# A change to a kernel

A Trainium2 kernel in raw Bass. Each change is traced through the code before it is run; then its result is given, and at the end why.

## The inputs

From the reference program:

~~~python
D_MODEL = 1024
BATCH = 1
SEQ = 256
DEPTH = 2
N_MIXERS = 3
RET_HEADS = 4
RET_QK_DIM = D_MODEL // RET_HEADS
RET_V_DIM = 2 * D_MODEL // RET_HEADS
RET_CHUNK = 256
S5_WIDTH = D_MODEL
S5_GROUP = 16
S5_GROUPS = S5_WIDTH // S5_GROUP
S5_STATE = 64
S5_CHUNK = 1024
S5_DT_MIN = 1e-3
S5_DT_MAX = 1e-1
MOBA_HEADS = 8
MOBA_HEAD_DIM = D_MODEL // MOBA_HEADS
MOBA_BLOCK = 256
MOBA_TOPK = 3
MOBA_Q_CHUNK = 32
D_FF = 3584
N_EXPERTS = 8
TOP_K = 2
MOE_BLOCK = 256
NORM_EPS = 1e-6
NEG_INF = -1e30
kernel_name = 'hybrid_retention_s5_moba_moe_trunk'
~~~

The reference program's inputs, by name, type and shape:

~~~text
x: float32 [1, 256, 1024]
norm_mix: float32 [2, 1024]
norm_ffn: float32 [2, 1024]
norm_final: float32 [1024]
ret_w_in: float32 [1, 1024, 6144]
ret_gn: float32 [1, 2048]
ret_w_out: float32 [1, 2048, 1024]
s5_w_in: float32 [1, 1024, 1024]
s5_a_re: float32 [1, 64, 64]
s5_a_im: float32 [1, 64, 64]
s5_log_step: float32 [1, 64]
s5_b_re: float32 [1, 64, 64, 16]
s5_b_im: float32 [1, 64, 64, 16]
s5_c_re: float32 [1, 64, 16, 64]
s5_c_im: float32 [1, 64, 16, 64]
s5_d: float32 [1, 1024]
s5_w_out: float32 [1, 1024, 2048]
moba_w_in: float32 [0, 1024, 3072]
moba_w_out: float32 [0, 1024, 1024]
ffn_w_gate: float32 [1, 1024, 3584]
ffn_w_up: float32 [1, 1024, 3584]
ffn_w_down: float32 [1, 3584, 1024]
moe_router: float32 [1, 1024, 8]
moe_w_gate: float32 [1, 8, 1024, 3584]
moe_w_up: float32 [1, 8, 1024, 3584]
moe_w_down: float32 [1, 8, 3584, 1024]
~~~

## The kernel

This version passes the check below. Parts that the changes do not touch are left out, as marked.

~~~python
import math
from contextlib import ExitStack
import numpy as np
import concourse.bass as bass
from concourse import mybir
F32 = mybir.dt.float32
F32R = mybir.dt.float32r
I32 = mybir.dt.int32
ALU = mybir.AluOpType
ACT = mybir.ActivationFunctionType
AX_X = mybir.AxisListType.X
P = 128
D = 1024
SEQ = 256
TT = SEQ // P
KT = D // P
EPS = 1e-6
HEADS = 4
# ... lines 19 to 23 left out
FRAME = 64
FRAMES = SEQ // STEP // FRAME
QUARTERS = 4
QPAIRS = PAIRS // QUARTERS
# ... lines 28 to 31 left out
STEPS = FF // FC
FT = FC // P
EXPERTS = 8
SLOTS = P
UNIT = 2048
RAW = 6
SPLIT = 3
AHEAD = 3
FFN_UNITS = 6 * STEPS
RET_U0 = 0
RET_UNITS = 8 * HEADS
FFN_U0 = RET_U0 + RET_UNITS
# ... lines 44 to 46 left out
MOE_U0 = S5_U0 + S5_IN_UNITS + S5_OUT_UNITS
SPARE = 4
SPARE_U0 = MOE_U0 + RAW + AHEAD
C_IDENT = 0
C_EVEN = C_IDENT + P
C_ODD = C_EVEN + 1
C_EPS = C_ODD + 1
C_ZERO = C_EPS + 1
C_FIRST = C_IDENT + P + 8
C_DECAY = C_FIRST
# ... lines 57 to 63 stand in the diff
PI_3 = TWO_PI - PI_1 - PI_2
ROUND = 1.5 * 2 ** 23
PI_F32 = 3.1415925
def constants():
    c = np.zeros((P, C_COLS), np.float32)
    key = np.arange(P)[:, None].astype(np.float64)
    query = np.arange(SEQ)[None, :].astype(np.float64)
    for h in range(HEADS):
        log_gamma = np.log1p(-np.exp2(-5.0 - h))
        decay = np.where(query >= key, np.exp(log_gamma * np.maximum(query - key, 0)), 0)
        c[:, C_DECAY + h * SEQ:C_DECAY + (h + 1) * SEQ] = decay * DK ** -0.5
    c[:, C_IDENT:C_IDENT + P] = np.eye(P)
    c[:, C_IOTA:C_IOTA + P] = np.arange(P)[None, :]
    c[:, C_TRI:C_TRI + P] = np.arange(P)[:, None] < np.arange(P)[None, :]
    c[:, C_ONES:C_ONES + P] = 1
# ... lines 79 to 84 stand in the diff
def ffn_first(s):
    return 0 if s == 0 else 6 * s - 2
def is_first(e):
    return e is None or isinstance(e, int) and e == 0
# ... lines 89 to 92 left out
def trunk(nc, A, consts, out):
    with ExitStack() as ctx:
        def sem(name):
            return ctx.enter_context(nc.semaphore(name))
        base = 16512
        def place(name, shape, dt, offset):
            return nc.alloc_sbuf_tensor_at(name, [P, *shape], dt, offset=base + offset)
# ... lines 100 to 107 stand in the diff
        xt_hi = place("x_transposed_hi", [KT, SEQ], F32R, H_OFF + 16384)
        xt_lo = place("x_transposed_lo", [KT, SEQ], F32R, H_OFF + 24576)
        K_OFF = H_OFF + 32768
        cos_t = place("cos_table", [QUARTERS, QPAIRS * FRAME], F32, K_OFF)
        sin_t = place("sin_table", [QUARTERS, QPAIRS * FRAME], F32, K_OFF + 8192)
        bb = [[place("b_rows_re", [PAIRS, 2 * GROUP_W], F32, K_OFF + 16384),
               place("b_rows_im", [PAIRS, 2 * GROUP_W], F32, K_OFF + 20480)],
              [place("ab_rows_re", [PAIRS, 2 * GROUP_W], F32, K_OFF + 24576),
               place("ab_rows_im", [PAIRS, 2 * GROUP_W], F32, 98304 + 4 * C_DECAY)]]
        W_OFF = K_OFF + 28672
        ht_hi = [place(f"act_transposed_hi{b}", [TT, FT, P], F32R, W_OFF + 4096 * b) for b in range(2)]
        ht_lo = [place(f"act_transposed_lo{b}", [TT, FT, P], F32R, W_OFF + 8192 + 4096 * b) for b in range(2)]
# ... lines 120 to 153 left out
        scan_tmp = place("scan_tmp", [FRAMES, QPAIRS * FRAME], F32, K_OFF + 24576)
        turned = place("turned", [FRAMES, QPAIRS * FRAME], F32, 73728 + 16384)
# ... lines 156 to 158 left out
        glu_gate = place("glu_gate", [TT, 512], F32, W_OFF + 24576)
        glu_out = place("glu_out", [TT, 512], F32, W_OFF + 28672)
        spare = [place(f"weights_spare{i}", [UNIT], F32, offset)
                 for i, offset in enumerate((W_OFF + 24576, W_OFF + 32768, H_OFF + 16384, H_OFF + 24576))]
        gain_row = place("ffn_gain_row", [D], F32, K_OFF)
        hn_t = place("normed_transposed", [KT, SEQ], F32, K_OFF + 4096)
# ... lines 165 to 176 stand in the diff
            small_at[0] += size
            assert small_at[0] <= H_OFF
            return place(name, shape, dt, small_at[0] - size)
        gains = small("gains", [7 * KT])
        g_gn = gains[:, 4 * KT:6 * KT]
        d_skip = gains[:, 6 * KT:7 * KT]
        ssq = small("sum_of_squares", [TT])
        std = small("std", [TT])
        rstd = small("rstd", [TT])
        bn_s = small("bn_stats", [TT, 6])
        bn_a = small("bn_mean_var", [TT, 2])
        hstd = small("head_std", [TT])
# ... lines 189 to 198 left out
        turn_re = small("frame_turn_re", [PAIRS])
        turn_im = small("frame_turn_im", [PAIRS])
        car = small("carry", [2, 2, QPAIRS])
        router = small("router", [KT, EXPERTS])
        logit = small("logits", [TT, EXPERTS])
        top = small("top", [TT, 8])
        r_gt = small("is_above_second", [TT, EXPERTS])
        r_eq = small("is_second", [TT, EXPERTS])
        r_cum = small("count_of_second", [TT, EXPERTS])
        r_n = small("n_above", [TT])
        chosen = small("chosen", [TT, EXPERTS])
# ... lines 210 to 216 stand in the diff
        PS = ctx.enter_context(nc.psum_tensor("PS", [P, 8, 512], F32))
        ident = cst[:, C_IDENT:C_IDENT + P]
        iota = cst[:, C_IOTA:C_IOTA + P]
        tri = cst[:, C_TRI:C_TRI + P]
        ones = cst[:, C_ONES:C_ONES + P]
        eps = cst[:, C_EPS:C_EPS + 1]
# ... lines 223 to 232 left out
        used = sem("units_used")
        x_landed = [sem(f"x_landed{t}") for t in range(TT)]
        c_landed = sem("first_constants_landed")
        c2_landed = sem("constants_landed")
# ... lines 237 to 250 left out
        hn0_ready = sem("normed0_ready")
        hn1_ready = sem("normed1_ready")
# ... lines 253 to 304 left out
        sy_added = sem("s5_y_added")
        gelu_done = sem("gelu_done")
        glu_sig = sem("glu_sigmoid_done")
        glu_read = sem("glu_gate_read")
# ... lines 309 to 316 stand in the diff
        rank_done = sem("rank_done")
        keys_done = sem("keys_done")
        pick_ready = sem("pick_ready")
        pick_g_ready = sem("pick_gated_ready")
        gathered = sem("gathered")
        xg_hi_ready = sem("gathered_hi_ready")
        xg_lo_ready = sem("gathered_lo_ready")
        put_t_done = sem("put_transposed")
        put_ready = sem("put_ready")
        y0_copied = sem("expert_rows0_copied")
        y1_copied = sem("expert_rows1_copied")
        scattered = sem("scattered")
        scatter_added = sem("scatter_added")
# ... lines 330 to 334 left out
        def count(static, e=None, per=0):
            return static if e is None else e * per + static
# ... lines 337 to 373 left out
        def _(sp):
            for t in range(TT):
                sp.dma_start(resid[:, t, :], A["x"][0, t * P:(t + 1) * P, :]).then_inc(x_landed[t], 16)
            sp.dma_start(gain_rows[0:16, :], A["norm_mix"].rearrange("l (k p) -> (l k) p", p=P)).then_inc(g_landed, 16)
            sp.dma_start(gain_rows[16:32, :], A["norm_ffn"].rearrange("l (k p) -> (l k) p", p=P)).then_inc(g_landed, 16)
            sp.dma_start(gain_rows[32:48, :], A["ret_gn"][0].rearrange("(k p) -> k p", p=P)).then_inc(g_landed, 16)
            sp.dma_start(gain_rows[48:56, :], A["s5_d"][0].rearrange("(k p) -> k p", p=P)).then_inc(g_landed, 16)
            def load(n, kt, src, e=None):
                if is_spare(n, e):
                    signal = spare_landed[n - SPARE_U0]
                    if n == SPARE_U0:
                        sp.wait_ge(resid_ready, 3)
                        sp.wait_ge(used, MOE_U0)
                else:
                    signal = landed[ring_number(n, e) % RAW]
                    if n >= RAW:
                        last = n - RAW
                        if is_first(e) and SPARE_U0 <= n and last - SPARE < SPARE_U0:
                            last -= SPARE
# ... lines 393 to 413 stand in the diff
            sp.wait_ge(stored, 16 * TT)
        @block.gpsimd
        def _(pool):
            n_self = [0]
            def link(ins):
                n_self[0] += 1
                ins.then_inc(pool_self, 1)
                pool.wait_ge(pool_self, n_self[0])
            def tt(o, a, b, op):
                link(nc.gpsimd.tensor_tensor(o, a, b, op))
# ... lines 424 to 445 left out
            nc.gpsimd.tensor_tensor(p4[q, :], p4[q, :], p5[q, :], ALU.add).then_inc(den_done, 1)
# ... lines 447 to 527 left out
            pool.wait_ge(used, S5_U0)
# ... lines 529 to 551 left out
            pool.wait_ge(used, S5_U0 + S5_IN_UNITS)
            for qt in range(QUARTERS):
# ... lines 554 to 558 left out
                nc.gpsimd.tensor_tensor(frames(turned[:, :, :]), frames(scan[:, 0]), sin_q, ALU.mult).then_inc(turned_ready, 1)
                if qt < QUARTERS - 1:
                    pool.wait_ge(turned_ready, qt + 1)
                    pool.wait_ge(im_part_ready, qt + 1)
                    x_im = frames(states[qt % 2][:, 1])
                    nc.gpsimd.tensor_tensor(x_im, x_im, frames(turned[:, :, :]), ALU.add).then_inc(st_im_ready, 1)
# ... lines 565 to 574 stand in the diff
            def link(ins):
                n_self[0] += 1
                ins.then_inc(act_self, 1)
                act.wait_ge(act_self, n_self[0])
# ... lines 579 to 585 stand in the diff
                if is_spare(n, e):
                    act.wait_ge(spare_landed[n - SPARE_U0], 16)
                else:
                    r = ring_number(n, e)
                    act.wait_ge(landed[r % RAW], count(16 * (r // RAW + 1), e, 16 * (FFN_UNITS // RAW)))
                if n >= SPLIT:
                    act.wait_ge(used, count(n - SPLIT + 1, e, FFN_UNITS))
                copy(w_hi[:, n % SPLIT, :], raw_unit(n, e)).then_inc(hi_ready, 1)
            def norm_rows(i):
# ... lines 595 to 603 left out
                nc.scalar.activation(hn[:, 0, :], resid[:, 0, :], ACT.Square, accum_out=ssq[:, 0:1]).then_inc(ssq0_done, 1)
# ... lines 605 to 608 left out
                nc.scalar.activation(std[:, :], ssq[:, :], ACT.Sqrt, scale=1.0 / D, bias=eps).then_inc(std_done, 1)
                if i < 3:
                    act.wait_ge(rstd_done, i + 1)
                    nc.scalar.activation(hn[:, 1, :], resid[:, 1, :], ACT.Copy, scale=rstd[:, 1:2]).then_inc(hn1_ready, 1)
            def norm_split(i):
                gain = (gains[:, 0:KT], gains[:, 2 * KT:3 * KT], gains[:, KT:2 * KT])[i]
                act.wait_ge(gains_ready, 1)
                for bank in range(KT // 2):
                    act.wait_ge(xt_done, KT // 2 * i + bank + 1)
                    for j in range(2):
                        kt = 2 * bank + j
# ... lines 620 to 622 left out
            def ffn(u0, s0, tts, e=None, each=None):
                silu_at = {ffn_first(s) + 4: s for s in range(STEPS)}
                evac_at = {7 if s == 0 else 41 if s == STEPS - 1 else 6 * s + 6: s for s in range(STEPS)}
                for i in range(FFN_UNITS):
                    if i in silu_at:
                        s = s0 + silu_at[i]
                        act.wait_ge(used, count(u0 + ffn_first(silu_at[i]) + 2, e, FFN_UNITS))
                        if s:
                            act.wait_ge(mult_done, count(s, e, STEPS))
                        nc.scalar.activation(gated[:, 0:tts, :], PS[:, 0:tts, :], ACT.Silu).then_inc(silu_done, 1)
                    if i in evac_at:
                        s = s0 + evac_at[i]
                        act.wait_ge(act_t_done, count(s + 1, e, STEPS))
# ... lines 636 to 645 left out
            copy(gains[:, :], PS[:, 7, 0:7 * KT]).then_inc(gains_ready, 1)
# ... lines 647 to 657 left out
            for h in range(HEADS):
                f0 = ret_first(h)
                last = RET_UNITS if h == HEADS - 1 else ret_first(h + 1)
                for n in range(f0, last):
# ... lines 662 to 672 left out
                    if n == f0 + 4:
                        act.wait_ge(used, f0 + 2)
                        copy(qk_t[:, :, :, :], PS[:, 0:2, :].rearrange("p a (b c) -> p a b c", b=2)).then_inc(qk_copied, 1)
                    if h and n == f0:
                        act.wait_ge(used, ret_first(h - 1) + 6)
# ... lines 678 to 680 left out
                    if h == 1 and n == f0 + 2:
                        act.wait_ge(par_t, 1)
                        copy(par[:, :, :], PS[:, 4, 0:5 * PAIRS].rearrange("p (a m) -> p a m", a=5)).then_inc(par_ready, 1)
                    if h == HEADS - 1 and n == f0 + 8:
                        act.wait_ge(used, f0 + 6)
# ... lines 686 to 704 left out
            def evac_turned(tables, copied):
                for j, t in enumerate(tables):
                    copy(t[:, :, :], PS[:, 4 + 2 * j:6 + 2 * j, :].rearrange("p a (b c) -> p (a b) c", c=P)).then_inc(copied, 1)
# ... lines 708 to 710 left out
            def copy_u(c):
                act.wait_ge(used, S5_U0 + c + 1)
                copy(u_t[:, 2 * c:2 * c + 2, :], PS[:, U_BANK[c], :].rearrange("p (a b) -> p a b", a=2)).then_inc(u_copied, 1)
# ... lines 714 to 721 left out
            def magnitudes(q):
                c = slice(QPAIRS * q, QPAIRS * (q + 1))
                copy(mag_t[:, q, :, 1:FRAME], mag2[:, c].unsqueeze(2).to_broadcast([P, QPAIRS, FRAME - 1])).then_inc(mag_ready, 1)
                copy(mag_t[:, q, :, 0:1], cst[:, C_ZERO:C_ZERO + 1].unsqueeze(1).to_broadcast([P, QPAIRS, 1])).then_inc(mag_ready, 1)
# ... lines 726 to 739 left out
            for i in range(4):
                r = slice(32 * i, 32 * i + 32)
                copy(direct[r, :, r], PS[r, 7, 0:KT * 32].rearrange("p (k n) -> p k n", k=KT)).then_inc(direct_ready, 1)
            for q in range(1, QUARTERS):
                magnitudes(q)
            for q in range(QUARTERS):
# ... lines 746 to 755 left out
                copy(xt_hi[:, k, :], gelu_t[:, k, :]).then_inc(xhi_ready, 1)
            act.wait_ge(sy_done, QUARTERS)
            split_hi(S5_U0 + 6)
            for n in range(7, S5_IN_UNITS + S5_OUT_UNITS):
                if n == 11:
                    act.wait_ge(used, S5_U0 + 8)
                    nc.scalar.activation(glu_gate[:, :, :], PS[:, 2:4, :], ACT.Sigmoid).then_inc(glu_sig, 1)
                split_hi(S5_U0 + n)
            for i in range(2):
                split_hi(MOE_U0 + i)
            act.wait_ge(used, MOE_U0)
            act.wait_ge(glu_read, 1)
            nc.scalar.activation(glu_gate[:, :, :], PS[:, 6:8, :], ACT.Sigmoid).then_inc(glu_sig, 1)
            norm_rows(3)
# ... lines 770 to 808 stand in the diff
            with act.If(flag > 0):
                experts(1)
            norm_rows(4)
        @block.vector
        def _(dve):
            n_self = [0]
            def link(ins):
                n_self[0] += 1
                ins.then_inc(dve_self, 1)
                dve.wait_ge(dve_self, n_self[0])
            def tt(o, a, b, op):
                return nc.vector.tensor_tensor(o, a, b, op)
            def split_lo(n, e=None):
                dve.wait_ge(hi_ready, count(n + 1, e, FFN_UNITS))
                tt(w_lo[:, n % SPLIT, :], raw_unit(n, e), w_hi[:, n % SPLIT, :].bitcast(F32),
                   ALU.subtract).then_inc(lo_ready, 1)
            def norm_rows(i):
# ... lines 826 to 829 left out
                nc.vector.scalar_tensor_tensor(out=hn[:, 1, :], in0=resid[:, 1, :], scalar=1.0, in1=resid[:, 1, :],
                                               op0=ALU.mult, op1=ALU.mult, accum_out=ssq[:, 1:2]).then_inc(ssq1_done, 1)
# ... lines 832 to 834 left out
                if i < 3:
                    nc.vector.tensor_scalar(hn[:, 0, :], resid[:, 0, :], rstd[:, 0:1], None, ALU.mult).then_inc(hn0_ready, 1)
            def norm_split(i):
                gain = (gains[:, 0:KT], gains[:, 2 * KT:3 * KT], gains[:, KT:2 * KT])[i]
                dve.wait_ge(gains_ready, 1)
                for bank in range(KT // 2):
                    dve.wait_ge(xhi_ready, KT // 2 * i + bank + 1)
                    for j in range(2):
                        kt = 2 * bank + j
# ... lines 844 to 847 left out
            def ffn(u0, s0, tts, e=None, each=None):
                mult_at = {ffn_first(s) + 6: s for s in range(STEPS)}
                evac_at = {7 if s == 0 else 41 if s == STEPS - 1 else 6 * s + 6: s for s in range(STEPS)}
                for i in range(FFN_UNITS):
                    if i in mult_at:
                        s = s0 + mult_at[i]
                        dve.wait_ge(silu_done, count(s + 1, e, STEPS))
                        dve.wait_ge(used, count(u0 + ffn_first(mult_at[i]) + 4, e, FFN_UNITS))
                        if s:
                            dve.wait_ge(act_t_done, count(s, e, STEPS))
                        tt(act_rows[:, 0:tts, :], gated[:, 0:tts, :], PS[:, tts:2 * tts, :], ALU.mult).then_inc(mult_done, 1)
                    if i in evac_at:
                        s = s0 + evac_at[i]
                        dve.wait_ge(act_hi, count(s + 1, e, STEPS))
# ... lines 862 to 880 left out
            def decay(h):
                dve.wait_ge(scores_done, h + 1)
                if h == 0:
                    dve.wait_ge(c2_landed, 16)
                c = C_DECAY + h * SEQ
                tt(scores[:, 0:SEQ], PS[:, 2, 0:SEQ], cst[:, c:c + SEQ], ALU.mult)
                tt(scores[:, SEQ:SEQ + P], PS[:, 2, SEQ:SEQ + P], cst[:, c:c + P], ALU.mult).then_inc(decayed, 1)
# ... lines 888 to 908 left out
            for h in range(HEADS):
                f0 = ret_first(h)
                last = RET_UNITS if h == HEADS - 1 else ret_first(h + 1)
                for n in range(f0, last):
# ... lines 913 to 921 left out
                    if n == f0 + 6 and h:
                        dve.wait_ge(used, f0 + 4)
# ... lines 924 to 930 left out
                if h == 0:
                    dve.wait_ge(used, f0 + 4)
# ... lines 933 to 936 left out
            dve.wait_ge(used, FFN_U0)
# ... lines 938 to 944 left out
            dve.wait_ge(used, S5_U0)
# ... lines 946 to 949 left out
            dve.wait_ge(used, S5_U0 + 2)
# ... lines 951 to 959 left out
            def gelu_lo(q):
                k = slice(2 * q, 2 * q + 2)
                dve.wait_ge(xhi_ready, 3 * (KT // 2) + q + 1)
                tt(xt_lo[:, k, :], gelu_t[:, k, :], xt_hi[:, k, :].bitcast(F32), ALU.subtract).then_inc(xlo_ready, 1)
# ... lines 964 to 970 left out
            dve.wait_ge(used, S5_U0 + 2)
            for q in range(QUARTERS):
# ... lines 973 to 982 left out
                for f in range(FRAMES):
                    first = scan[:, :, f, :].rearrange("p j (m s) -> p j m s", s=FRAME)[:, :, :, 0]
                    if f:
                        last = scan[:, :, f - 1, :].rearrange("p j (m s) -> p j m s", s=FRAME)[:, :, :, FRAME - 1]
# ... lines 987 to 1000 left out
                if q == 0:
                    dve.wait_ge(used, S5_U0 + 3)
                if q == 1:
                    dve.wait_ge(used, S5_U0 + 4)
# ... lines 1005 to 1009 left out
                tt(x_re, x_re, tmp, ALU.subtract).then_inc(st_re_ready, 1)
# ... lines 1011 to 1013 left out
                if q == QUARTERS - 1:
                    tt(x_im, x_im, by_frame(turned[:, :, :]), ALU.add).then_inc(st_im_ready, 1)
# ... lines 1016 to 1035 left out
            for i in range(2):
                split_lo(MOE_U0 + i)
# ... lines 1038 to 1041 left out
            dve.wait_ge(ssq0_done, 4)
            for t, ready in enumerate((hn0_ready, hn1_ready)):
                nc.vector.scalar_tensor_tensor(out=hn[:, t, :], in0=resid[:, t, :], scalar=rstd[:, t:t + 1], in1=gain_row[:, :],
                                               op0=ALU.mult, op1=ALU.mult).then_inc(ready, 1)
# ... lines 1046 to 1054 stand in the diff
                link(nc.vector.max(top[:, t, :], logit[:, t, :]))
            nc.vector.tensor_scalar(neg_top[:, :], top[:, :, 0], -1.0, None, ALU.mult).then_inc(top_done, 1)
            for t in range(TT):
                second = top[:, t, 1:2]
                nc.vector.tensor_scalar(r_gt[:, t, :], logit[:, t, :], second, None, ALU.is_gt)
                link(nc.vector.tensor_scalar(r_eq[:, t, :], logit[:, t, :], second, None, ALU.is_equal))
                nc.vector.tensor_tensor_scan(r_cum[:, t, :], ones[:, 0:EXPERTS], r_eq[:, t, :], 0.0, ALU.mult, ALU.add)
            link(nc.vector.tensor_reduce(r_n[:, :], r_gt[:, :, :], AX_X, ALU.add))
            link(nc.vector.tensor_scalar(r_n[:, :], r_n[:, :], -1.0, 2.0, ALU.mult, ALU.add))
            for t in range(TT):
                link(nc.vector.tensor_scalar(r_cum[:, t, :], r_cum[:, t, :], r_n[:, t:t + 1], None, ALU.is_le))
            link(tt(r_eq[:, :, :], r_eq[:, :, :], r_cum[:, :, :], ALU.mult))
            tt(chosen[:, :, :], r_gt[:, :, :], r_eq[:, :, :], ALU.add).then_inc(chosen_done, 1)
            dve.wait_ge(chosen_done, 1)
            dve.wait_ge(exp_done, TT)
            link(tt(r_exp[:, :, :], r_exp[:, :, :], chosen[:, :, :], ALU.mult))
            link(nc.vector.tensor_reduce(r_n[:, :], r_exp[:, :, :], AX_X, ALU.add))
            link(nc.vector.reciprocal(r_n[:, :], r_n[:, :]))
            for t in range(TT):
                link(nc.vector.tensor_scalar(gate_w[:, t, :], r_exp[:, t, :], r_n[:, t:t + 1], None, ALU.mult))
# ... lines 1075 to 1142 stand in the diff
            dve.wait_ge(fin_landed, 16)
            for t in range(TT):
                nc.vector.scalar_tensor_tensor(out=hn[:, t, :], in0=resid[:, t, :], scalar=rstd[:, t:t + 1],
                                               in1=final_gain[:, :], op0=ALU.mult, op1=ALU.mult).then_inc(out_ready, 1)
        @block.tensor
        def _(pe):
            def mm(o, l, r, start, stop):
                return nc.tensor.matmul(o, l, r, start=start, stop=stop)
            def split_ready(n, e=None):
                pe.wait_ge(lo_ready, count(n + 1, e, FFN_UNITS))
# ... lines 1153 to 1156 left out
            def rows_unit(n, half, banks, x_hi, x_lo, e=None, norm_i=None):
# ... lines 1158 to 1160 left out
                for k in range(4):
                    kt = 4 * half + k
# ... lines 1163 to 1167 left out
                ins.then_inc(used, 1)
            def cols_unit(n, bank, norm_i=None):
# ... lines 1170 to 1181 left out
                ins.then_inc(used, 1)
            def out_unit(n, half, tts, a_hi, a_lo, first, last, e=None):
# ... lines 1184 to 1193 left out
                ins.then_inc(used, 1)
            def transposes(i):
                pe.wait_ge(hn0_ready, i + 1)
                pe.wait_ge(hn1_ready, i + 1)
# ... lines 1198 to 1206 left out
            def x_ready(i, kt):
                if i is not None and kt % 2 == 0:
                    pe.wait_ge(xlo_ready, KT // 2 * i + max(2, kt // 2 + 1))
# ... lines 1210 to 1215 left out
            def ffn(u0, s0, tts, x_hi, x_lo, e=None, after_up0=None, each=None, before_last=None):
                def turn(s):
                    pe.wait_ge(mult_done, count(s0 + s + 1, e, STEPS))
                    turn_rows(up_banks(tts)).then_inc(act_t_done, 1)
                def down(s, half, i):
                    if half == 0:
                        pe.wait_ge(act_lo, count(s0 + s + 1, e, STEPS))
                    out_unit(u0 + i, half, tts, ht_hi[s % 2], ht_lo[s % 2], s == 0, s == STEPS - 1, e)
                for s in range(STEPS):
                    f0 = ffn_first(s)
                    if s0 + s:
                        pe.wait_ge(silu_done, count(s0 + s, e, STEPS))
# ... lines 1228 to 1230 left out
                    if s0 + s:
                        pe.wait_ge(act_lo, count(s0 + s, e, STEPS))
# ... lines 1233 to 1251 left out
            nc.tensor.transpose(PS[:, 7, 0:7 * KT], gain_rows[0:7 * KT, :],
                                cst[0:7 * KT, C_IDENT:C_IDENT + 7 * KT]).then_inc(gains_t, 1)
# ... lines 1254 to 1261 left out
            for h in range(HEADS):
# ... lines 1263 to 1287 left out
                mm(PS[:, 2, :], scores[:, SEQ:SEQ + P], v_rows[:, 1, :], False, True).then_inc(y_done, 1)
# ... lines 1289 to 1377 left out
            for t in range(TT):
                for kt in range(KT):
                    ins = mm(PS[:, 6, t * EXPERTS:(t + 1) * EXPERTS], hn_t[:, kt, t * P:(t + 1) * P], router[:, kt, :],
                             kt == 0, kt == KT - 1)
            ins.then_inc(logits_done, 1)
            pe.wait_ge(chosen_done, 1)
            mm(PS[:, 6, 32:32 + EXPERTS], tri, chosen[:, 0, :], True, True)
            mm(PS[:, 6, 40:40 + EXPERTS], ones, chosen[:, 0, :], True, False)
# ... lines 1386 to 1433 stand in the diff
                experts(1)
_INS = ["x", "norm_mix", "norm_ffn", "norm_final", "ret_w_in", "ret_gn", "ret_w_out", "s5_w_in", "s5_a_re", "s5_a_im",
        "s5_log_step", "s5_b_re", "s5_b_im", "s5_c_re", "s5_c_im", "s5_d", "s5_w_out", "ffn_w_gate", "ffn_w_up",
        "ffn_w_down", "moe_router", "moe_w_gate", "moe_w_up", "moe_w_down"]
def kernel(**inputs):
# ... lines 1439 to 1442 left out
    for name in _INS:
        a = np.ascontiguousarray(inputs[name])
# ... lines 1445 to 1447 left out
    consts = nc.dram_tensor("in_constants", (P, C_COLS), F32, kind="ExternalInput").ap()
# ... lines 1449 to 1452 left out
~~~

## The check

Each version is built for the chip and then run in the instruction-level simulator with its race detector on. The run must end, and the outputs must be finite and agree with the reference within bounds. A version can fail by a data race, a semaphore race, a deadlock, NaN or inf, wrong values, a read of memory that it has not written, or a refusal by the build. The simulator fills memory that was never written with NaN and refuses most reads of bytes that still belong to an earlier tile.

## Change 1, to the kernel above

~~~diff
--- before.py
+++ after.py
@@ -57,7 +57,13 @@
 C_IOTA = C_DECAY + HEADS * SEQ
 C_TRI = C_IOTA + P
 C_ONES = C_TRI + P
-C_COLS = C_ONES + P
+C_FIRST_ROW = C_ONES + P
+C_LOADED = C_FIRST_ROW + TT * EXPERTS
+C_NOTHING = C_LOADED
+C_COLS = C_NOTHING + D
+ROWS = EXPERTS * SLOTS
+DISPATCH_ROWS = 1 + 2 * ROWS
+LAST = EXPERTS - 1
 TWO_PI = 2 * math.pi
 PI_1 = 6.28125
 PI_2 = float(np.float32(round((TWO_PI - PI_1) * 2 ** 21) / 2 ** 21))
@@ -79,6 +85,7 @@
     odd = (np.arange(P) // GROUP_W) % 2
     c[:, C_EVEN], c[:, C_ODD] = 1 - odd, odd
     c[:, C_EPS] = EPS
+    c[:, C_FIRST_ROW:C_LOADED] = SLOTS * np.tile(np.arange(EXPERTS), TT)[None, :]
     return c
 def ret_first(h):
     return 0 if h == 0 else 8 * h - 2
@@ -100,8 +107,8 @@
         raw = place("weights_raw", [RAW, UNIT], F32, 0)
         w_hi = place("weights_hi", [SPLIT, UNIT], F32R, 49152)
         w_lo = place("weights_lo", [SPLIT, UNIT], F32R, 73728)
-        cst = place("constants", [C_COLS], F32, 98304)
-        SMALL = 98304 + 4 * C_COLS
+        cst = place("constants", [C_LOADED], F32, 98304)
+        SMALL = 98304 + 4 * C_LOADED
         H_OFF = SMALL + 5120
         resid = place("residual", [TT, D], F32, H_OFF)
         hn = place("normed_rows", [TT, D], F32, H_OFF + 8192)
@@ -165,12 +172,15 @@
         xg_hi = place("gathered_hi", [KT, SLOTS], F32R, K_OFF + 12288)
         xg_lo = place("gathered_lo", [KT, SLOTS], F32R, K_OFF + 16384)
         y_rows = place("expert_rows", [D], F32, K_OFF + 20480)
-        hn_hi = place("normed_rows_hi", [TT, D], F32R, K_OFF)
-        hn_lo = place("normed_rows_lo", [TT, D], F32R, H_OFF + 8192)
-        pick = place("pick", [TT, SLOTS], F32R, K_OFF + 24576)
+        pick = place("pick", [TT, SLOTS], F32, K_OFF + 24576)
         pick_g = place("pick_gated", [TT, SLOTS], F32, K_OFF + 25600)
         put_g = place("put_gated", [TT, P], F32, K_OFF + 26624)
         final_gain = place("final_gain_row", [D], F32, H_OFF + 16384)
+        slot_rows = place("slot_rows", [D], F32, H_OFF + 20480)
+        back = [[place(f"row_back{t}{j}", [D], F32, W_OFF + 24576 + 8192 * t + 4096 * j) for j in range(2)] for t in range(TT)]
+        to_slots = nc.dram_tensor("rows_by_slot", (DISPATCH_ROWS, D), F32, kind="Internal").ap()
+        from_slots = [nc.dram_tensor(f"results_by_slot{p}", (1 + SLOTS * n, D), F32, kind="Internal").ap()
+                      for p, n in enumerate((LAST, EXPERTS))]
         small_at = [SMALL]
         def small(name, shape, dt=F32):
             size = -(-4 * math.prod(shape) // 32) * 32
@@ -210,7 +220,14 @@
         r_exp = small("exp", [TT, EXPERTS])
         neg_top = small("neg_top", [TT])
         gate_w = small("gate_weight", [TT, EXPERTS])
-        key = [small(f"slot_key{b}", [TT, EXPERTS + 1]) for b in range(2)]
+        key = small("slot_key", [TT, EXPERTS])
+        r_second = small("is_in_second_pass", [TT, EXPERTS])
+        row_of = [small(f"row_of_pass{b}", [TT, EXPERTS]) for b in range(2)]
+        pair_sum = small("pair_sum", [TT])
+        pair = small("pair", [3, 2, TT])
+        pair_i = small("pair_index", [3, 2, TT], I32)
+        share = small("share", [2, 2, TT])
+        share_tmp = small("share_tmp", [TT, EXPERTS])
         unused = small("unused", [2])
         most = small("largest_count", [1])
         over = small("over", [1], I32)
@@ -309,8 +326,12 @@
         hnt_done = sem("normed_transposed_done")
         hnt_copied = sem("normed_transposed_copied")
         logits_done = sem("logits_done")
-        hn_hi_ready = sem("normed_rows_hi_ready")
-        hn_lo_ready = sem("normed_rows_lo_ready")
+        nothing_landed = sem("zero_rows_landed")
+        rows_known = sem("row_numbers_ready")
+        rows_sent = sem("rows_sent_to_slots")
+        slots_landed = sem("slot_rows_landed")
+        y_sent = sem("expert_rows_sent")
+        rows_back = sem("rows_back")
         top_done = sem("top_done")
         exp_done = sem("exp_done")
         chosen_done = sem("chosen_done")
@@ -393,21 +414,47 @@
                         sp.wait_ge(lo_ready, count(last + 1, e, FFN_UNITS))
                 sp.dma_start(raw_unit(n, e).rearrange("p (k n) -> p k n", k=kt),
                              src.rearrange("(k p) n -> p k n", p=P)).then_inc(signal, 16)
+            zeros = consts[:, C_NOTHING:C_NOTHING + D]
             for n, (kt, src) in enumerate(static_sources()):
                 load(n, kt, src)
-            def experts(u0):
-                def expert(e):
+                i = n - FFN_U0 - 8
+                if 0 <= i < 2 * EXPERTS:
+                    sp.dma_start(to_slots[1 + i * SLOTS:1 + (i + 1) * SLOTS, :], zeros).then_inc(nothing_landed, 16)
+            for p in range(2):
+                sp.dma_start(from_slots[p][0:1, :], zeros[0:1, :]).then_inc(nothing_landed, 16)
+            def slot_range(p, e):
+                return bass.ds(e * SLOTS + (1 + ROWS * p), SLOTS)
+            def load_slots(p, e):
+                sp.wait_ge(gathered, count(EXPERTS * p, e, 1))
+                sp.dma_start(slot_rows[:, :], to_slots[slot_range(p, e), :]).then_inc(slots_landed, 16)
+            def send_y(p, e):
+                sp.wait_ge(y0_copied, count(EXPERTS * p + 1, e, 1))
+                sp.wait_ge(y1_copied, count(EXPERTS * p + 1, e, 1))
+                sp.dma_start(from_slots[p][slot_range(0, e), :], y_rows[:, :]).then_inc(y_sent, 16)
+            def experts(p):
+                u0 = MOE_U0 + p * EXPERTS * FFN_UNITS
+                if p:
+                    load_slots(p, 0)
+                def expert(e, first, last):
                     for i, (kt, src) in enumerate(ffn_sources(
                             A["moe_w_gate"][0, e], A["moe_w_up"][0, e], A["moe_w_down"][0, e])):
+                        if i == 10 and not first:
+                            send_y(p, e - 1)
+                        if i == 24 and not last:
+                            if first and not p:
+                                sp.wait_ge(rows_sent, 16 * 2 * TT)
+                            load_slots(p, e + 1)
                         load(u0 + i, kt, src, e)
-                expert(0)
-                with sp.Fori(1, EXPERTS) as e:
-                    expert(e)
-            experts(MOE_U0)
+                expert(0, True, False)
+                with sp.Fori(1, LAST) as e:
+                    expert(e, False, False)
+                expert(LAST, False, True)
+            experts(0)
             sp.wait_ge(keys_done, 1)
             flag = sp.value_load(over[0:1, 0:1], min_val=0, max_val=1)
             with sp.If(flag > 0):
-                experts(MOE_U0 + EXPERTS * FFN_UNITS)
+                experts(1)
+                send_y(1, LAST)
             for t in range(TT):
                 sp.wait_ge(out_ready, t + 1)
                 sp.dma_start(out[0, t * P:(t + 1) * P, :], hn[:, t, :]).then_inc(stored, 16)
@@ -565,10 +612,30 @@
                     pool.wait_ge(st_im_ready, qt + 1)
             pool.wait_ge(st_im_ready, QUARTERS)
             pool.dma_start(gain_row[:, :], A["norm_ffn"][1:2, :].to_broadcast([P, D])).then_inc(moe_landed, 16)
-            pool.wait_ge(hn_hi_ready, 1)
-            nc.gpsimd.tensor_tensor(hn_lo[:, :, :], hn[:, :, :], hn_hi[:, :, :].bitcast(F32), ALU.subtract).then_inc(hn_lo_ready, 1)
+            pool.wait_ge(hn0_ready, 4)
+            pool.wait_ge(hn1_ready, 4)
+            pool.wait_ge(rows_known, 1)
+            pool.wait_ge(nothing_landed, 16 * (2 * EXPERTS + 2))
+            for t in range(TT):
+                for j in range(2):
+                    pool.indirect_dma_start(to_slots, bass.IndirectOffsetOnAxis(ap=pair_i[:, 0, j, t:t + 1], axis=0),
+                                            hn[:, t, :], None).then_inc(rows_sent, 16)
             pool.wait_ge(lo_ready, SPARE_U0 + SPARE)
             pool.dma_start(final_gain[:, :], A["norm_final"].unsqueeze(0).to_broadcast([P, D])).then_inc(fin_landed, 16)
+            def rows_come_back(p):
+                for t in range(TT):
+                    for j in range(2):
+                        pool.indirect_dma_start(back[t][j][:, :], None, from_slots[p],
+                                                bass.IndirectOffsetOnAxis(ap=pair_i[:, 1 + p, j, t:t + 1], axis=0)
+                                                ).then_inc(rows_back, 16)
+            pool.wait_ge(y_sent, 16 * LAST)
+            rows_come_back(0)
+            pool.wait_ge(keys_done, 1)
+            flag = pool.value_load(over[0:1, 0:1], min_val=0, max_val=1)
+            with pool.If(flag > 0):
+                pool.wait_ge(y_sent, 16 * (LAST + EXPERTS))
+                pool.wait_ge(scatter_added, 1)
+                rows_come_back(1)
         @block.scalar
         def _(act):
             n_self = [0]
@@ -579,7 +646,7 @@
             def copy(o, i):
                 return nc.scalar.activation(o, i, ACT.Copy)
             act.dma_start(cst[:, 0:C_FIRST], consts[:, 0:C_FIRST]).then_inc(c_landed, 16)
-            act.dma_start(cst[:, C_FIRST:C_COLS], consts[:, C_FIRST:C_COLS]).then_inc(c2_landed, 16)
+            act.dma_start(cst[:, C_FIRST:C_LOADED], consts[:, C_FIRST:C_LOADED]).then_inc(c2_landed, 16)
             def load_sqrt():
                 nc.scalar.activation(unused[:, 0:1], unused[:, 1:2], ACT.Sqrt)
             def split_hi(n, e=None):
@@ -770,39 +837,40 @@
             split_hi(MOE_U0 + 2)
             act.wait_ge(hnt_done, 1)
             copy(hn_t[:, 0:4, :], PS[:, 0:2, :].rearrange("p a (b c) -> p (a b) c", c=SEQ)).then_inc(hnt_copied, 1)
-            act.wait_ge(logits_done, 1)
-            copy(hn_hi[:, :, :], hn[:, :, :]).then_inc(hn_hi_ready, 1)
             act.wait_ge(top_done, 1)
             for t in range(TT):
                 nc.scalar.activation(r_exp[:, t, :], logit[:, t, :], ACT.Exp, bias=neg_top[:, t:t + 1]).then_inc(exp_done, 1)
             def gather_hi(g):
                 act.wait_ge(gathered, g)
                 copy(xg_hi[:, :, :], PS[:, 2:4, :].rearrange("p a (b c) -> p (a b) c", c=SLOTS)).then_inc(xg_hi_ready, 1)
+            def y_out(p, e):
+                act.wait_ge(used, count(MOE_U0 + (p * EXPERTS + 1) * FFN_UNITS, e, FFN_UNITS))
+                if not (isinstance(e, int) and e == 0 and p == 0):
+                    act.wait_ge(y_sent, count(16 * EXPERTS * p - 16 * p, e, 16))
+                copy(y_rows[:, 0:512], PS[:, 4, :]).then_inc(y0_copied, 1)
             def experts(p):
                 u0 = MOE_U0 + p * EXPERTS * FFN_UNITS
-                gather_hi(9 * p + 1)
+                gather_hi(EXPERTS * p + 1)
                 if p:
                     for i in range(AHEAD):
                         split_hi(u0 + i)
-                def expert(e, last):
+                def expert(e, first, last):
                     def each(i):
-                        if i == 2:
-                            act.wait_ge(used, count(u0, e, FFN_UNITS))
-                            copy(y_rows[:, 0:512], PS[:, 4, :]).then_inc(y0_copied, 1)
-                        if i == 19:
-                            act.wait_ge(put_t_done, count(8 * p + 1, e, 1))
+                        if i == 2 and not first:
+                            y_out(p, e - 1)
+                        if i == 19 and last and p == 0:
+                            act.wait_ge(put_t_done, 1)
                             copy(put_g[:, :, :], PS[:, 6, 0:2 * P].rearrange("p (a b) -> p a b", a=2)).then_inc(put_ready, 1)
                     ffn(u0, STEPS * (1 + EXPERTS * p), 1, e, each)
-                    gather_hi(count(9 * p + 2, e, 1))
                     if not last:
+                        gather_hi(count(EXPERTS * p + 2, e, 1))
                         for i in range(AHEAD):
                             split_hi(u0 + FFN_UNITS + i, e)
-                expert(0, False)
-                with act.Fori(1, EXPERTS - 1) as e:
-                    expert(e, False)
-                expert(EXPERTS - 1, True)
-                act.wait_ge(used, u0 + EXPERTS * FFN_UNITS)
-                copy(y_rows[:, 0:512], PS[:, 4, :]).then_inc(y0_copied, 1)
+                expert(0, True, False)
+                with act.Fori(1, LAST) as e:
+                    expert(e, False, False)
+                expert(LAST, False, True)
+                y_out(p, LAST)
             experts(0)
             act.wait_ge(keys_done, 1)
             flag = act.value_load(over[0:1, 0:1], min_val=0, max_val=1)
@@ -1046,9 +1114,6 @@
             split_lo(MOE_U0 + 2)
             dve.wait_ge(hnt_done, 2)
             nc.vector.tensor_copy(hn_t[:, 4:8, :], PS[:, 2:4, :].rearrange("p a (b c) -> p (a b) c", c=SEQ)).then_inc(hnt_copied, 1)
-            nc.vector.memset(PS[:, 4, :], 0.0)
-            nc.vector.memset(PS[:, 5, :], 0.0)
-            nc.vector.memset(put_g[:, :, :], 0.0).then_inc(put_ready, 1)
             dve.wait_ge(logits_done, 1)
             link(nc.vector.tensor_copy(logit[:, :, :], PS[:, 6, 0:TT * EXPERTS].rearrange("p (t e) -> p t e", t=TT)))
             for t in range(TT):
@@ -1075,68 +1140,93 @@
             dve.wait_ge(rank_done, 1)
             link(nc.vector.tensor_scalar(r_cum[:, :, :], PS[:, 6, 32:32 + TT * EXPERTS].rearrange("p (t e) -> p t e", t=TT),
                                          1.0, None, ALU.add))
+            link(tt(r_cum[:, :, :], r_cum[:, :, :], chosen[:, :, :], ALU.mult))
+            link(nc.vector.tensor_scalar(key[:, :, :], r_cum[:, :, :], 1.0, None, ALU.subtract))
+            for t in range(TT):
+                ins = nc.vector.tensor_scalar(pick[:, t, :], iota, key[:, t, 0:1], None, ALU.is_equal)
+            ins.then_inc(pick_ready, 1)
+            first_row = cst[:, C_FIRST_ROW:C_LOADED].rearrange("p (t e) -> p t e", t=TT)
+            def both_choices(i, rows):
+                link(nc.vector.tensor_reduce(pair[:, i, 0, :], rows, AX_X, ALU.max))
+                link(nc.vector.tensor_reduce(pair_sum[:, :], rows, AX_X, ALU.add))
+                link(tt(pair[:, i, 1, :], pair_sum[:, :], pair[:, i, 0, :], ALU.subtract))
+            link(nc.vector.tensor_scalar(r_second[:, :, :], r_cum[:, :, :], float(SLOTS), None, ALU.is_gt))
+            link(tt(r_cum[:, :, :], r_cum[:, :, :], first_row, ALU.add))
+            link(nc.vector.scalar_tensor_tensor(out=r_cum[:, :, :], in0=r_second[:, :, :], scalar=float(ROWS - SLOTS),
+                                                in1=r_cum[:, :, :], op0=ALU.mult, op1=ALU.add))
+            link(tt(r_cum[:, :, :], r_cum[:, :, :], chosen[:, :, :], ALU.mult))
+            both_choices(0, r_cum[:, :, :])
+            nc.vector.tensor_copy(pair_i[:, 0, :, :], pair[:, 0, :, :]).then_inc(rows_known, 1)
+            link(tt(row_of[1][:, :, :], r_cum[:, :, :], r_second[:, :, :], ALU.mult))
+            link(tt(row_of[0][:, :, :], r_cum[:, :, :], row_of[1][:, :, :], ALU.subtract))
+            link(nc.vector.scalar_tensor_tensor(out=row_of[1][:, :, :], in0=r_second[:, :, :], scalar=-float(ROWS),
+                                                in1=row_of[1][:, :, :], op0=ALU.mult, op1=ALU.add))
+            link(nc.vector.memset(row_of[0][:, :, LAST:EXPERTS], 0.0))
             for b in range(2):
-                link(nc.vector.memset(key[b][:, :, :], -1.0))
-            link(tt(r_cum[:, :, :], r_cum[:, :, :], chosen[:, :, :], ALU.mult))
-            link(nc.vector.tensor_scalar(key[0][:, :, 0:EXPERTS], r_cum[:, :, :], 1.0, None, ALU.subtract))
-            link(nc.vector.tensor_scalar(key[1][:, :, 0:EXPERTS], r_cum[:, :, :], 1.0 + SLOTS, None, ALU.subtract))
+                both_choices(1 + b, row_of[b][:, :, :])
+                for j in range(2):
+                    for t in range(TT):
+                        link(nc.vector.scalar_tensor_tensor(
+                            out=share_tmp[:, t, :], in0=row_of[b][:, t, :], scalar=pair[:, 1 + b, j, t:t + 1],
+                            in1=gate_w[:, t, :], op0=ALU.is_equal, op1=ALU.mult, accum_out=share[:, b, j, t:t + 1]))
+            link(nc.vector.tensor_copy(pair_i[:, 1:3, :, :], pair[:, 1:3, :, :]))
             link(nc.vector.tensor_reduce(most[:, :], PS[:, 6, 64:64 + EXPERTS], AX_X, ALU.max))
             link(nc.vector.tensor_scalar(most[:, :], most[:, :], float(SLOTS), None, ALU.is_gt))
             nc.vector.tensor_copy(over[:, :], most[:, :]).then_inc(keys_done, 1)
             dve.wait_ge(keys_done, 1)
-            def column(e):
-                return slice(e, e + 1) if isinstance(e, int) else bass.ds(e, 1)
-            def make_pick(b, col):
-                for t in range(TT):
-                    ins = nc.vector.tensor_scalar(pick[:, t, :], iota, key[b][:, t, col], None, ALU.is_equal)
-                ins.then_inc(pick_ready, 1)
             def gather_lo(g):
                 dve.wait_ge(xg_hi_ready, g)
                 tt(xg_lo[:, :, :], PS[:, 2:4, :].rearrange("p a (b c) -> p (a b) c", c=SLOTS), xg_hi[:, :, :].bitcast(F32),
                    ALU.subtract).then_inc(xg_lo_ready, 1)
-            def add_scattered(n):
-                dve.wait_ge(scattered, n)
+            def add_scattered():
+                dve.wait_ge(scattered, 1)
                 tt(resid[:, 0, :], resid[:, 0, :], PS[:, 2:4, :].rearrange("p a b -> p (a b)"), ALU.add)
                 tt(resid[:, 1, :], resid[:, 1, :], PS[:, 6:8, :].rearrange("p a b -> p (a b)"), ALU.add).then_inc(scatter_added, 1)
+            def add_back(p, t, j):
+                dve.wait_ge(rows_back, 16 * (4 * p + 2 * t + j + 1))
+                link(nc.vector.scalar_tensor_tensor(out=resid[:, t, :], in0=back[t][j][:, :], scalar=share[:, p, j, t:t + 1],
+                                                    in1=resid[:, t, :], op0=ALU.mult, op1=ALU.add))
+            def y_out(p, e):
+                dve.wait_ge(used, count(MOE_U0 + (p * EXPERTS + 1) * FFN_UNITS, e, FFN_UNITS))
+                if not (isinstance(e, int) and e == 0 and p == 0):
+                    dve.wait_ge(y_sent, count(16 * EXPERTS * p - 16 * p, e, 16))
+                nc.vector.tensor_copy(y_rows[:, 512:1024], PS[:, 5, :]).then_inc(y1_copied, 1)
             def experts(p):
                 u0 = MOE_U0 + p * EXPERTS * FFN_UNITS
-                if p:
-                    nc.vector.memset(put_g[:, :, :], 0.0).then_inc(put_ready, 1)
-                make_pick(p, slice(0, 1))
-                gather_lo(9 * p + 1)
+                gather_lo(EXPERTS * p + 1)
                 if p:
                     for i in range(AHEAD):
                         split_lo(u0 + i)
-                def expert(e, last):
+                def expert(e, first, last):
                     def each(i):
-                        if i == 2:
-                            dve.wait_ge(used, count(u0, e, FFN_UNITS))
-                            nc.vector.tensor_copy(y_rows[:, 512:1024], PS[:, 5, :]).then_inc(y1_copied, 1)
-                            make_pick(p, column(e + 1))
-                        if i == 8:
-                            add_scattered(count(9 * p + 1, e, 1))
-                        if i == 10:
+                        if i == 2 and not first:
+                            y_out(p, e - 1)
+                        if i == 10 and last and p == 0:
                             for t in range(TT):
-                                ins = nc.vector.tensor_scalar(pick_g[:, t, :], iota, key[p][:, t, column(e)],
-                                                              gate_w[:, t, column(e)], ALU.is_equal, ALU.mult)
+                                ins = nc.vector.tensor_scalar(pick_g[:, t, :], iota, key[:, t, LAST:EXPERTS],
+                                                              gate_w[:, t, LAST:EXPERTS], ALU.is_equal, ALU.mult)
                             ins.then_inc(pick_g_ready, 1)
+                        if last and p == 0 and i in (26, 29, 32, 35):
+                            add_back(0, (i - 26) // 6, (i - 26) // 3 % 2)
                     ffn(u0, STEPS * (1 + EXPERTS * p), 1, e, each)
-                    gather_lo(count(9 * p + 2, e, 1))
                     if not last:
+                        gather_lo(count(EXPERTS * p + 2, e, 1))
                         for i in range(AHEAD):
                             split_lo(u0 + FFN_UNITS + i, e)
-                expert(0, False)
-                with dve.Fori(1, EXPERTS - 1) as e:
-                    expert(e, False)
-                expert(EXPERTS - 1, True)
-                dve.wait_ge(used, u0 + EXPERTS * FFN_UNITS)
-                nc.vector.tensor_copy(y_rows[:, 512:1024], PS[:, 5, :]).then_inc(y1_copied, 1)
-                add_scattered(9 * p + 9)
-                dve.wait_ge(scatter_added, 9 * p + 9)
+                expert(0, True, False)
+                with dve.Fori(1, LAST) as e:
+                    expert(e, False, False)
+                expert(LAST, False, True)
+                y_out(p, LAST)
             experts(0)
+            add_scattered()
+            dve.wait_ge(scatter_added, 1)
             flag = dve.value_load(over[0:1, 0:1], min_val=0, max_val=1)
             with dve.If(flag > 0):
                 experts(1)
+                for t in range(TT):
+                    for j in range(2):
+                        add_back(1, t, j)
             nc.vector.memset(ssq[:, :], 0.0).then_inc(resid_ready, 1)
             norm_rows(4)
             dve.wait_ge(ssq0_done, 5)
@@ -1386,48 +1476,56 @@
             mm(PS[:, 6, 40:40 + EXPERTS], tri, chosen[:, 1, :], False, True)
             mm(PS[:, 6, 64:64 + EXPERTS], ones, chosen[:, 0, :], True, False)
             mm(PS[:, 6, 64:64 + EXPERTS], ones, chosen[:, 1, :], False, True).then_inc(rank_done, 1)
-            def gather(n):
-                pe.wait_ge(pick_ready, n)
-                pe.wait_ge(hn_lo_ready, 1)
+            def turned(kt):
+                return PS[:, 2 + kt // 4, kt % 4 * P:(kt % 4 + 1) * P]
+            def gather_first():
+                pe.wait_ge(pick_ready, 1)
                 for kt in range(KT):
                     for t in range(TT):
-                        o = PS[:, 2 + kt // 4, kt % 4 * P:(kt % 4 + 1) * P]
-                        mm(o, hn_hi[:, t, kt * P:(kt + 1) * P], pick[:, t, :], t == 0, False)
-                        ins = mm(o, hn_lo[:, t, kt * P:(kt + 1) * P], pick[:, t, :], False, t == TT - 1)
+                        ins = mm(turned(kt), hn[:, t, kt * P:(kt + 1) * P], pick[:, t, :], t == 0, t == TT - 1)
                 ins.then_inc(gathered, 1)
-            def scatter(n):
-                pe.wait_ge(y0_copied, n)
-                pe.wait_ge(y1_copied, n)
-                pe.wait_ge(put_ready, n)
+            def turn_slots(p, e):
+                pe.wait_ge(slots_landed, count(16 * EXPERTS * p, e, 16))
+                for kt in range(KT):
+                    ins = nc.tensor.transpose(turned(kt), slot_rows[:, kt * P:(kt + 1) * P], ident)
+                ins.then_inc(gathered, 1)
+            def scatter():
+                pe.wait_ge(y0_copied, EXPERTS)
+                pe.wait_ge(y1_copied, EXPERTS)
+                pe.wait_ge(put_ready, 1)
                 for t in range(TT):
                     for dh in range(2):
                         ins = mm(PS[:, 2 + 4 * t + dh, :], put_g[:, t, :], y_rows[:, dh * 512:dh * 512 + 512], True, True)
                 ins.then_inc(scattered, 1)
             def experts(p):
                 u0 = MOE_U0 + p * EXPERTS * FFN_UNITS
-                gather(9 * p + 1)
-                def expert(e):
-                    pe.wait_ge(xg_lo_ready, count(9 * p + 1, e, 1))
+                if p == 0:
+                    gather_first()
+                else:
+                    turn_slots(p, 0)
+                def expert(e, last):
+                    pe.wait_ge(xg_lo_ready, count(EXPERTS * p + 1, e, 1))
                     def after_up0():
-                        scatter(count(9 * p + 1, e, 1))
+                        if p or not isinstance(e, int) or e > 0:
+                            pe.wait_ge(y0_copied, count(EXPERTS * p, e, 1))
+                            pe.wait_ge(y1_copied, count(EXPERTS * p, e, 1))
                     def each(s):
-                        if s == 2:
-                            pe.wait_ge(pick_g_ready, count(8 * p + 1, e, 1))
-                            pe.wait_ge(scatter_added, count(9 * p + 1, e, 1))
+                        if s == 2 and last and p == 0:
+                            pe.wait_ge(pick_g_ready, 1)
                             for t in range(TT):
                                 ins = nc.tensor.transpose(PS[:, 6, t * P:(t + 1) * P], pick_g[:, t, :], ident)
                             ins.then_inc(put_t_done, 1)
                     def before_last():
-                        gather(count(9 * p + 2, e, 1))
+                        if not last:
+                            turn_slots(p, e + 1)
                     ffn(u0, STEPS * (1 + EXPERTS * p), 1, xg_hi, xg_lo, e, after_up0, each, before_last)
-                expert(0)
-                with pe.Fori(1, EXPERTS - 1) as e:
-                    expert(e)
-                expert(EXPERTS - 1)
-                pe.wait_ge(xg_lo_ready, 9 * p + 9)
-                scatter(9 * p + 9)
-                pe.wait_ge(scatter_added, 9 * p + 9)
+                expert(0, False)
+                with pe.Fori(1, LAST) as e:
+                    expert(e, False)
+                expert(LAST, True)
             experts(0)
+            scatter()
+            pe.wait_ge(scatter_added, 1)
             pe.wait_ge(keys_done, 1)
             flag = pe.value_load(over[0:1, 0:1], min_val=0, max_val=1)
             with pe.If(flag > 0):
~~~

### Trace

1. Hunks in order.
 - Constants: `C_FIRST_ROW` (16 columns) goes on chip; `C_NOTHING` (1024 zero columns) stays in DRAM.
 - Placement: `hn_hi`/`hn_lo` removed; `pick` becomes F32; new `slot_rows`, `back[t][j]`, DRAM `to_slots` and `from_slots[0..1]`; new small tiles.
 - Semaphores: `nothing_landed`, `rows_known`, `rows_sent`, `slots_landed`, `y_sent`, `rows_back`.
 - SP: zero fills, `load_slots`, `send_y`, expert 7 peeled.
 - Pool: four indirect scatters of `hn`, then four indirect gathers per pass, and an `If`.
 - ACT: `y_out`, renumbered gathers.
 - DVE: memsets of banks 4 and 5 and of `put_g` removed; row numbers, shares, `add_back`, one `add_scattered`.
 - PE: `gather_first`, `turn_slots`, one `scatter`.

2. Space. `C_FIRST`=136, iota 1160, tri 1288, ones 1416, first row 1544, loaded 1560. `SMALL`=98304+6240=104544, `H_OFF`=109664, `K_OFF`=142432, `W_OFF`=171104. `back` ends at `W_OFF`+40960=212064; adding base 16512 gives 228576, below 229376. The spares already reach the same offset. Small tiles: two keys took 192 bytes; the new list takes 64+64+128+32+64+64+32+64=512. Growth is 320 bytes against an assert whose full total is left out.

3. Aliasing. `slot_rows` at `H_OFF`+20480..24576 lies in spare 2 (16384..24576), which is unit 11. Does `load_slots(0, 1)` at i=24 come too early? The load at i=23 has last=17 and waited for `lo_ready` past unit 17, so spare 2 has been read. `final_gain` ends at 20480. `back` covers spares 0 and 1 and is written only after `y_sent` 112, in expert 7. Both close.

4. Row numbers. For a chosen expert, r_cum=rank+1, plus 128e, plus 896 if above 128: pass 0 gives 1..1024, pass 1 gives 1025..2048. `DISPATCH_ROWS`=2049 covers them. Max and sum minus max give the two rows exactly. `row_of[0]` for expert 7 is zeroed, pointing at row 0, which holds zeros; a share taken there multiplies zero. `row_of[1]` subtracts 1024, giving 1..1024 in a 1025-row tensor. Dependent DVE operations are linked. `pair_i` slots 1 and 2 precede `gather_lo`, and so the y copies and `y_sent`.

5. DRAM writes. Sixteen fills cover rows 1..2048 and two cover row 0 of each result tensor: 18 fills, 288 = `16 * (2 * EXPERTS + 2)`. The pool waits for that, `rows_known` and both hn signals. SP waits `rows_sent` 64, the sum of all four, before the first slot load. Each scatter names distinct rows, since different tokens and experts have different numbers. The full sum is a sound wait.

6. Slot loop. Pass 0 loads e=1..7: values 16..112, matching `count(0, e, 16)`. Pass 1 e=0 lands at 128, e=7 at 240, again matching. `load_slots(e)` waits `gathered` 8p+e, so the previous transpose has read `slot_rows`, and that transpose had waited for its own load: only one load is in flight. Gather numbers on ACT and DVE are 1, 2..8, then 9..16; PE produces the same.

7. y loop. `y_out(0, k)` waits `y_sent` 16k: k=0 skips (or waits 0 through the register), k=3 needs 48, k=7 needs 112. `send_y(k)` waits both copies at k+1. Each copy waits for the previous send, so sends are serial. Pass 1: k=0 needs 112, k=7 needs 224; total 240 = `16 * (LAST + EXPERTS)`. Expert 7's pass 0 rows are read by `scatter`; the first pass 1 y copy waits on later `used` counts, which PE issues after it. Closed.

8. PSUM. Does dropping the memsets of banks 4 and 5 leave an unwritten read? The first y copy is now after expert 0's down products. For e>0, `after_up0` waits y copies e before those banks are rewritten; for pass 1, e=0 it waits 8. Banks 2, 3, 6 and 7 in the final scatter follow the evacuations, and `put_ready` closes bank 6. `scatter_added` 1 precedes pass 1's transposes.

9. Deadlock. SP at i=10 waits for copies made at i=2 of the same expert, when units through 9 have been issued. DVE at i=26 of expert 7 waits for `rows_back`, which needs the send of expert 6 at SP's i=10. No cycle appears. `put_g` is wholly written by ACT before `scatter`.

10. Accumulator: `share` is written through `accum_out` with no memset. Does it add to old bytes? The Trainium skill speaks of summing along the free dimension into the engine's accumulator, then an accumulator read out; nothing shows old memory entering. No finding.

11. Now the returns. `rows_come_back(0)` issues four DMAs with no wait between them, each `.then_inc(rows_back, 16)`. DVE waits `rows_back, 16 * (4 * p + 2 * t + j + 1)`: 16, 32, 48, 64 one after another, at i=26, 29, 32, 35. Does 16 mean that `back[0][0]` has landed? All four may be in flight, each posting increments from up to 16 engines. The DMA page of the Trainium skill warns of exactly this: two DMAs in flight on one semaphore can let a wait pass because the later DMA's early completions fill the count; one semaphore per in-flight slot is needed. It also says completion is not FIFO per issuing engine.

12. Could another wait make the sum certain? Pool has none between the four; DVE's only guard for each tile is the partial count. Only 64 (and 128 in pass 1) is a full sum. So waits at 16, 32 and 48 can be met by different increments, and `back[t][j]` can be read while being written. `nothing_landed` and `rows_sent` are waited for at their sums, and `slots_landed` and `y_sent` are serial, so `rows_back` stands alone. The remedy of DVE being late at i=26 is timing, not order.

13. Pass 1 reuse of `back`: Pool waits `scatter_added`, after the linked pass 0 adds. The same partial counts recur there.

14. Weighing. Arithmetic, rows, slots, y buffers and PSUM ordering close. The fault is the partial waits on `rows_back`, present on every schedule since the four DMAs are unordered; it reaches the detector as an ambiguous wait, with a data race on `back` as its consequence. A lenient treatment of DMAs on one queue is the main way to a pass. The forecast is a semaphore race at the first `add_back`.

Verdict before the run: it fails with a semaphore race (chance of passing: 30 in 100).

### Result

The version failed with a semaphore race.

~~~text
SemaphoreRace: DVE (I-4698) waits for semaphore $197 rows_back >= 16, which can be met by Pool (I-1711) (incremented it to 16) and also by Pool (I-1720) (incremented it to 64): on hardware the wait may pass after either.
~~~

## Trying a fix

Steps 11 and 12 found it: `add_back(0, 0, 0)` waits for `rows_back >= 16`, which Pool's first gather (I-1711) or a later one (I-1720) can meet. Every wait needs the pass's full sum, 64 or 128, which takes no further semaphores.

~~~diff
--- before.py
+++ after.py
@@ -1184,5 +1184,5 @@
                 tt(resid[:, 1, :], resid[:, 1, :], PS[:, 6:8, :].rearrange("p a b -> p (a b)"), ALU.add).then_inc(scatter_added, 1)
             def add_back(p, t, j):
-                dve.wait_ge(rows_back, 16 * (4 * p + 2 * t + j + 1))
+                dve.wait_ge(rows_back, 16 * 2 * TT * (p + 1))
                 link(nc.vector.scalar_tensor_tensor(out=resid[:, t, :], in0=back[t][j][:, :], scalar=share[:, p, j, t:t + 1],
                                                     in1=resid[:, t, :], op0=ALU.mult, op1=ALU.add))
~~~

Only all four gathers together reach 64. Pass 1's gathers follow `scatter_added`, hence the pass 0 waits, and 128 is the final sum. Pool issues all four after `y_sent` 112 without needing DVE's adds, so no new cycle appears. No space or semaphore is added. The main risk is a hidden second fault, such as `share` taken through `accum_out` without clearing, or a failed bound on values. Chance of passing: 77 in 100.

The patched version passed the check.

The pass confirms that the ambiguity is gone for the waits that ran; whether pass 1 was entered is not shown, and no chip ran the patched version. The patch cures the fault, giving up the first adds' overlap with the later gathers. "Every wait needs the pass's full sum" holds only while the four share `rows_back`; a semaphore for each tile would also do. No other printed line waits for `rows_back`.

## Why change 1 failed

The rule that decides is on the Trainium skill's page about DMA: when two DMAs in flight share a semaphore, a later one's early completions can fill the count that was meant for an earlier one. Before the change no such wait existed: expert rows reached `resid` through PSUM, ordered by `scattered`. A chip could be harmed too, as that page reports stale reads on trn2 from this pattern.

The trace in hindsight. Steps 11 and 12 decided it, and step 14 ranked the semaphore race first; the data race on `back` that step 14 names as its consequence was not reported. The patched version bears out step 10 for pass 0: `accum_out` without a memset did no harm in the simulator. It also bears out pass 0's row numbers, slot loop and y buffers there, which the patch leaves as they were. Step 2 left the sum of the small tiles unformed because those lines are left out; the version was built, so the assert held. What step 13 says of pass 1 rests on reading the code.

To carry over. When several DMAs that may be in flight together share one semaphore, check that each wait counts every increment that is ordered neither after that wait nor after the increments it counts, or give each DMA its own semaphore. A wait for part of the sum of DMAs that nothing orders names no particular transfer, even when one queue issued them in order.
